# A change to a kernel

A Trainium2 kernel in raw Bass. Each change is traced through the code before it is run; then its result is given, and at the end why.

## The inputs

From the reference program:

~~~python
D_MODEL = 1024
BATCH = 1
SEQ = 512
DEPTH = 2
DEC_BATCH = 8
DEC_SEQ = 1
PAST_LEN = 1024
PAGE_SIZE = 128
N_EVEN = (DEPTH + 1) // 2
N_ODD = DEPTH // 2
A_WIDTH = D_MODEL // 2
DH_A = 128
H_A = A_WIDTH // DH_A
DK_B = 128
DV_B = 128
H_B = (D_MODEL // 2) // DK_B
PROJ_SPLITS = (A_WIDTH, 2 * A_WIDTH, 3 * A_WIDTH, 3 * A_WIDTH + H_B * DK_B,
               3 * A_WIDTH + 2 * H_B * DK_B, 3 * A_WIDTH + 2 * H_B * DK_B + H_B * DV_B)
N_PROJ = 3 * A_WIDTH + 2 * H_B * DK_B + 2 * H_B * DV_B
DILATED = ((128, 1), (512, 4), (2048, 16))
W_MAX = 2048
Q_BLOCK = 128
NUM_BUCKETS = 32
MAX_DISTANCE = 2048
HGRN_CHUNK = 64
POOL_WINDOWS = (2, 4, 8, 16)
POOL_GROUP = D_MODEL // 4
POOL_KEEP = 15
N_GROUPS = 4
EXPERTS_PER_GROUP = 8
N_EXPERTS = 32
TOP_K = 2
D_EXPERT = 512
MOE_BLOCK = 128
MOE_BLOCK_SMALL = 8
EPS = 1e-6
kernel_name = 'hybrid_dilated_hgrn2_pool_hmoe_step'
_drawn_inputs = setup_inputs
def setup_inputs(seed: int = 0) -> dict:
    key = jax.random.key(seed)
    ks = jax.random.split(key, 23)
    f32 = jnp.float32
    l_buf = min(W_MAX, PAST_LEN)
    def nrm(k, shape, scale):
        return jax.random.normal(k, shape, f32) * scale
    return {
        'x_prompt': nrm(ks[0], (BATCH, SEQ, D_MODEL), 1.0),
        'x_sample': nrm(ks[1], (DEC_BATCH, DEC_SEQ, D_MODEL), 1.0),
        'cache_win_k': nrm(ks[2], (N_EVEN, DEC_BATCH, l_buf, H_A, DH_A), 1.0),
        'cache_win_v': nrm(ks[3], (N_EVEN, DEC_BATCH, l_buf, H_A, DH_A), 1.0),
        'state_hgrn': nrm(ks[4], (N_EVEN, DEC_BATCH, H_B, DK_B, DV_B), 0.3),
        'state_pool': nrm(ks[5], (N_ODD, DEC_BATCH, POOL_KEEP, D_MODEL), 1.0),
        'rel_bias': nrm(ks[6], (NUM_BUCKETS, H_A), 0.5),
        'norm_mix': 1.0 + nrm(ks[7], (DEPTH, D_MODEL), 0.05),
        'norm_ffn': 1.0 + nrm(ks[8], (DEPTH, D_MODEL), 0.05),
        'norm_final': 1.0 + nrm(ks[9], (D_MODEL,), 0.05),
        'w_in': nrm(ks[10], (N_EVEN, D_MODEL, N_PROJ), D_MODEL ** -0.5),
        'w_out': nrm(ks[11], (N_EVEN, A_WIDTH + H_B * DV_B, D_MODEL), (A_WIDTH + H_B * DV_B) ** -0.5),
        'hgrn_lb': nrm(ks[12], (N_EVEN + 1, H_B * DK_B), 0.5),
        'hgrn_gnorm': 1.0 + nrm(ks[13], (N_EVEN, DV_B), 0.05),
        'pool_w': nrm(ks[14], (N_ODD, len(POOL_WINDOWS), POOL_GROUP, POOL_GROUP), POOL_GROUP ** -0.5),
        'pool_scale': 1.0 + nrm(ks[15], (N_ODD, D_MODEL), 0.05),
        'moe_wg_group': nrm(ks[16], (DEPTH, D_MODEL, N_GROUPS), D_MODEL ** -0.5),
        'moe_bg_group': nrm(ks[17], (DEPTH, N_GROUPS), 0.01),
        'moe_wg_exp': nrm(ks[18], (DEPTH, D_MODEL, N_EXPERTS), D_MODEL ** -0.5),
        'moe_bg_exp': nrm(ks[19], (DEPTH, N_EXPERTS), 0.01),
        'moe_w1': nrm(ks[20], (DEPTH, N_EXPERTS, D_MODEL, D_EXPERT), D_MODEL ** -0.5),
        'moe_w3': nrm(ks[21], (DEPTH, N_EXPERTS, D_MODEL, D_EXPERT), D_MODEL ** -0.5),
        'moe_w2': nrm(ks[22], (DEPTH, N_EXPERTS, D_EXPERT, D_MODEL), D_EXPERT ** -0.5),
    }
def setup_inputs(seed=0):
    import zlib
    import numpy as np
    out = dict(_drawn_inputs(seed))
    spreads = {}
    factors = {'moe_bg_group': 3.428, 'moe_bg_exp': 2.817}
    for name, (base, spread) in spreads.items():
        noise = np.random.default_rng([zlib.crc32(name.encode()), seed]).standard_normal(out[name].shape)
        drawn = base * np.exp(spread * noise) if base else spread * noise
        out[name] = __import__('jax').numpy.asarray(drawn.astype(out[name].dtype))
    for name, factor in factors.items():
        out[name] = (out[name] * factor).astype(out[name].dtype)
    return out
~~~

## The kernel

This version passes the check below. Parts that the changes do not touch are left out, as marked.

~~~python
from contextlib import ExitStack
import numpy as np
import concourse.bass as bass
from concourse import mybir
ALU = mybir.AluOpType
ACT = mybir.ActivationFunctionType
F32 = mybir.dt.float32
I32 = mybir.dt.int32
U32 = mybir.dt.uint32
AX = mybir.AxisListType
P = 128
D = 1024
KC = D // P
SEQ = 512
NT = SEQ // P
NB = 8
TILES = NT + 1
TOK = SEQ + NB
HEADS = 4
# ... lines 20 to 23 left out
NG = 4
EPG = 8
NE = 32
FE = 512
FC = FE // P
CAP = 64
NOV = 2 * TOK // (CAP + 1)
YROWS = TOK
NOWHERE = 4096
PAIRS = NE // 2
# ... lines 34 to 36 left out
PIECE = 4096
ZEROS = 4096
RING = 6
# ... lines 40 to 44 left out
KEEP = 15
# ... lines 46 to 50 left out
def shape_constants():
# ... lines 52 to 54 left out
    def columns(dist):
        dist = np.asarray(dist)
        ok = dist >= 0
        d = np.where(ok, dist, 0)
        mult = sum(((d % s == 0) & (d <= w) & ok).astype(np.int32) for w, s in BRANCHES)
        out = np.zeros((BUCKETS + 1, len(d)), np.float32)
        out[bucket(d), np.arange(len(d))] = mult > 0
        out[BUCKETS] = np.where(mult > 0, np.log(np.maximum(mult, 1)), NEG)
        return out
# ... lines 64 to 83 left out
    for g, w in enumerate(WINDOWS):
        own = ((s <= t) & (t - s < w)).astype(np.float32)
        before = (P + t - s < w).astype(np.float32)
# ... lines 87 to 97 left out
def build(nc, a, outs, consts):
# ... lines 99 to 106 left out
    with ExitStack() as ctx:
        ring = ctx.enter_context(nc.sbuf_tensor("ring", [P, RING, PIECE], F32))
        ARENA = 28600
        arena = ctx.enter_context(nc.sbuf_tensor("arena", [P, ARENA], F32))
        ps = ctx.enter_context(nc.psum_tensor("ps", [P, 8, 512], F32))
        def sem(name):
            return ctx.enter_context(nc.semaphore(name))
        def at(lo, *shape):
            n = int(np.prod(shape))
            assert lo + n <= ARENA, (lo, shape)
            v = arena[:, lo:lo + n]
            if len(shape) == 1:
                return v
            names = "abcd"[:len(shape)]
            return v.rearrange(f"p ({' '.join(names)}) -> p {' '.join(names)}",
                               **{k: s for k, s in zip(names, shape)})
        def wide(ap, shape, axis):
            return ap.unsqueeze(axis).broadcast_to(shape)
# ... lines 125 to 187 left out
        OVER_SLOT = (2, 3, 4)
# ... lines 189 to 200 left out
        xgT = at(16072, KC, 2 * CAP)
        sg = at(17096, FE)
        hact = at(17608, FE)
        hactT = at(26900, FC, 2 * CAP)
        gain = [at(18120, D)]
# ... lines 206 to 215 left out
        g4 = at(R + 425, TILES, NG)
# ... lines 217 to 219 left out
        sel = at(R + 485, TILES, NG, EPG)
# ... lines 221 to 223 left out
        member = at(17112, TILES, 2, CAP)
        goes = at(19208, TILES, 2, NE)
# ... lines 226 to 232 stand in the diff
        rank_of = at(R + 1581, TILES, 2)
        gslot = at(R + 2013, PAIRS)
# ... lines 235 to 239 left out
        ovf = at(R + 1701, NOV)
# ... lines 241 to 243 left out
        oblock = at(O + 640, TILES, 2, NOV)
        ogoes = at(O + 800, TILES, 2, NOV)
        oweighs = at(O + 960, TILES, 2, NOV)
        above = at(O + 1120, TILES, 2, NOV + 1)
# ... lines 248 to 251 left out
        oxslot = at(O + 1640, NOV).bitcast(U32)
        oyslot = at(O + 1656, NOV).bitcast(U32)
        ogslot = at(O + 1672, NOV)
        osecond = at(O + 1688, NOV)
        assert THR * NE <= 288 and NOV <= 24 and CAP > NOV and PAIRS == 16
        poolc = at(22216, 3, len(WINDOWS), P)
        poolstate = at(22216 + 1536, 2, len(WINDOWS), NB)
        prev = at(23816, D)
# ... lines 260 to 267 stand in the diff
        tri = at(C + 256, P)
        NSMALL = CAP + THR + TILES + NE + 2 * TILES
# ... lines 270 to 278 left out
        eps = at(ARENA - 1, 1)
# ... lines 280 to 344 left out
        state_stored = sem("state_stored")
# ... lines 346 to 364 left out
        wo_done = sem("wo_done")
# ... lines 366 to 398 left out
        pool_in = sem("pool_in")
        mix_done = sem("mix_done")
        mixT_ready = sem("mixT_ready")
        pool_done = sem("pool_done")
        y_final = sem("y_final")
        wt_in = [sem(f"wt_in{j}") for j in range(3)]
        w1_used = sem("w1_used")
        xg_in = sem("xg_in")
        x_turned = sem("x_turned")
        xT_ready = sem("xT_ready")
        h_done = sem("h_done")
# ... lines 410 to 413 left out
        y_done = sem("y_done")
# ... lines 415 to 418 left out
        over_step = [sem(f"over_step{l}") for l in range(2)]
# ... lines 420 to 426 left out
        QB, FB, IB, QA, KA, VA, GB = range(7)
        COLUMN = {QA: 0, KA: 1, VA: 2, QB: 3, FB: 4, IB: 5, GB: 6}
        SLOT_OF = {QB: 0, VA: 1, IB: 2, FB: 3, QA: 4, KA: 5, GB: 0}
        TURNED_PARTS = (QB, FB, QA, KA)
# ... lines 431 to 434 left out
        UNIT = {what: u for u, what in enumerate(PLAN)}
# ... lines 436 to 449 left out
        def step_at(s):
            first = 2 * UNIT[VA, 0] - 1
# ... lines 452 to 466 left out
        def row_at(s):
            first = 2 * UNIT[GB, 3]
            return s - first if first <= s < first + TILES else None
        def stage_at(s):
            first = 2 * UNIT[QB, 0]
            return ((s - first) // 8, (s - first) % 8) if first <= s < first + 8 * HEADS else None
        def update_at(s):
            first = 2 * (SAMPLE0 + 2)
            return s - first if first <= s < first + NB else None
        QUERIES_AT = 2 * UNIT[KA, 0] + 1
# ... lines 477 to 484 stand in the diff
        stv = ring[:, STATE_SLOT, :].rearrange("p (b h v) -> p b h v", b=NB, h=HEADS)
# ... lines 486 to 491 left out
        def pair_rows(name, layer, i):
            return a[name][layer, bass.ds(2 * i, 2), :, :].rearrange("a (p k) f -> p a (k f)", p=P)
        def chained(eng, signal):
            n = [0]
            def link(instruction):
                n[0] += 1
                instruction.then_inc(signal, 1)
                eng.wait_ge(signal, n[0])
# ... lines 500 to 502 left out
        def _(sp):
# ... lines 504 to 514 left out
            def spread_rows(b):
                sp.dma_start(ivb[b % 4], i_rows[b:b + 1, :].partition_broadcast(P).rearrange("p a d -> p (a d)")).then_inc(iv_in, 16)
            def cache(name, half, slot):
                for b in range(NB // 2):
                    src = a[name][0, half * NB // 2 + b].rearrange("r h d -> r (h d)")
                    dst = kvv[:, slot, b]
                    for to, of in ((dst[:, 0, :], src[PAST - P:PAST, :]),
                                   (dst[0:96, 1, :], src[512:893:4, :]),
                                   (dst[96:P, 1, :], src[0:497:16, :])):
                        sp.dma_start(to, of).then_inc(ring_in[slot], 16)
# ... lines 525 to 555 left out
            for l in range(2):
                sp.dma_start(wr[:, l, :, 0:NG], a["moe_wg_group"][l].rearrange("(k p) g -> p k g", p=P)).then_inc(router_in, 16)
                sp.dma_start(wr[:, l, :, NG:], a["moe_wg_exp"][l].rearrange("(k p) g -> p k g", p=P)).then_inc(router_in, 16)
                sp.dma_start(rbias[:, l, 0:NG], a["moe_bg_group"][l:l + 1, :].partition_broadcast(P).rearrange("p a d -> p (a d)")).then_inc(router_in, 16)
                sp.dma_start(rbias[:, l, NG:], a["moe_bg_exp"][l:l + 1, :].partition_broadcast(P).rearrange("p a d -> p (a d)")).then_inc(router_in, 16)
# ... lines 561 to 564 left out
            with nc.allow_non_contiguous_dma(reason="2048 words of two norm weights, by column, once"):
                for l in range(2):
                    sp.dma_start(gain_of_router[:, l, :], a["norm_ffn"][l].rearrange("(k p) -> p k", p=P)).then_inc(router_in, 16)
# ... lines 568 to 579 stand in the diff
                for t in range(TILES):
                    n = rows_of(t)
                    src = y_rows[l].rearrange("(k r) d -> r k d", k=2)[t * P:t * P + n]
                    sp.dma_start(gat[t][0:n], src).then_inc(x_in[t], 16)
            for l in range(2):
                for j in ((0, 1, 2), (1, 2, 0))[l]:
# ... lines 586 to 590 left out
                        sp.wait_ge(o_done, NSTEP)
                    if l == 0 and j == 2:
# ... lines 593 to 602 stand in the diff
                with sp.If(n_over > 0):
                    sp.wait_ge(y_done, PAIRS * (l + 1))
                    with sp.Fori(0, NOV) as j:
                        with sp.If(n_over > j):
                            e = sp.value_load(tables[l][0:1, bass.ds(j, 1)], min_val=0, max_val=NE - 1)
                            for k, name in enumerate(("moe_w1", "moe_w3", "moe_w2")):
                                s = OVER_SLOT[k]
                                dst = w2v[:, s] if k == 2 else w1v[:, s]
                                sp.dma_start(dst, gate_rows(name, l, e)).then_inc(over_in[l], 16)
                            sp.wait_ge(over_step[l], over_count(j, ROWS))
# ... lines 613 to 625 left out
        def _(pool):
            pool.dma_start(masks, consts["c_masks"].rearrange("p (a b) -> p a b", a=4)).then_inc(masks_in, 16)
# ... lines 628 to 630 left out
            pool.dma_start(onehot[0:BUCKETS + 1], consts["c_onehot"]).then_inc(rel_in, 16)
# ... lines 632 to 634 left out
            pool.dma_start(bias_rows, wide(brow[0:HEADS], [HEADS, P, ROWW], 1)).then_inc(bias_moved, 16)
            pool.wait_ge(bias_moved, 16)
            pool.dma_start(toep, bass.AP(bias_rows.tensor, P - 1, [[ROWW - 1, P], [P * ROWW, HEADS], [1, SEQ]])).then_inc(bias_moved, 16)
            def zeroed(rows, signal):
                pool.dma_start(rows.rearrange("(a r) d -> a (r d)", r=ZEROS // D), consts["c_zero"].broadcast_to([2 * YROWS * D // ZEROS, ZEROS])).then_inc(signal, 16)
# ... lines 640 to 645 left out
            for b in range(NB):
                if b >= 2:
                    pool.wait_ge(key_scored, 2 * (b - 1))
                pool.dma_start(qrep[b % 2], q_rows[b:b + 1, :].partition_broadcast(P).rearrange("p a d -> p (a d)")).then_inc(qrep_in[b % 2], 16)
# ... lines 650 to 659 left out
            for l in range(2):
# ... lines 661 to 671 left out
                for i in range(PAIRS):
                    if i + 2 < PAIRS:
                        pool.wait_ge(x_turned, PAIRS * l + i + 2)
                        gather(l, xg, xslot[:, i + 2:i + 3], xg_in)
# ... lines 676 to 681 stand in the diff
                with pool.If(n_over > 0):
                    zeroed(y_over[l], over_xin[l])
# ... lines 684 to 686 left out
                    for j in range(NOV):
                        with pool.If(n_over > j):
                            gather(l, xg[0:CAP], oxslot[0:CAP, j:j + 1], over_xin[l])
                            pool.wait_ge(over_step[l], over_count(j, OUT))
# ... lines 691 to 700 left out
        def _(act):
            link = chained(act, act_chain)
            act.dma_start(gain0, a["norm_mix"][0:1, :].partition_broadcast(P).rearrange("p a d -> p (a d)")).then_inc(gain_in, 16)
            act.dma_start(at(C, 384), consts["c_square"]).then_inc(consts_in, 16)
            act.dma_start(small, consts["c_small"]).then_inc(consts_in, 16)
            def mean_root(i, t, x_, junk_):
                n = rows_of(t)
                r_ = rms[i % 2][0:n, t:t + 1]
                link(nc.scalar.activation(junk_[0:n], x_, ACT.Square, accum_out=r_))
                nc.scalar.activation(r_, r_, ACT.Sqrt, bias=eps[0:n], scale=1.0 / D).then_inc(root[i % 2], 1)
            PART = {QA: (qT, ACT.Copy), KA: (kT, ACT.Copy), QB: (qbT, ACT.Copy), FB: (fT, ACT.Sigmoid),
                    VA: (vtok, ACT.Copy), IB: (ib, ACT.Copy), GB: (gb, ACT.Copy)}
            def evacuate(unit, half=0):
# ... lines 714 to 717 left out
                if c == QB:
                    if m >= 2:
                        act.wait_ge(q_ready, m - 1)
                    cols = slice(half * HALF, (half + 1) * HALF)
                    nc.scalar.activation(eq[m % 2][:, cols], ps[:, piece % 2, 0:HALF], ACT.Exp, scale=-1.0)
                    nc.scalar.activation(dst[:, m, cols], ps[:, piece % 2, 0:HALF], fn).then_inc(piece_out, 1)
                elif c in TURNED_PARTS:
                    if unit == UNIT[QA, 0]:
                        act.wait_ge(q_ready, HEADS)
                    nc.scalar.activation(dst[:, m, half * HALF:(half + 1) * HALF], ps[:, piece % 2, 0:HALF], fn).then_inc(piece_out, 1)
# ... lines 728 to 731 left out
                    nc.scalar.activation(partial[0:32], ps[0:32, piece % 2, :], ACT.Copy)
                    nc.scalar.activation(partial[64:96], ps[64:96, piece % 2, :], ACT.Copy).then_inc(piece_out, 1)
# ... lines 734 to 740 stand in the diff
                    mean_root(0, t, xin[t][0:rows_of(t)], junk)
                if t:
# ... lines 743 to 830 left out
            for u in range(UNITS + 1):
# ... lines 832 to 842 left out
                if 1 <= m <= NSTEP and m % NT == 0:
                    act.wait_ge(state_ready, m)
                    h = m // NT - 1
                    act.dma_start(s_prompt[0, 0, h], state[:, h, :]).then_inc(state_stored, 16)
# ... lines 847 to 850 left out
                if u == UNIT[GB, NT]:
# ... lines 852 to 854 left out
                    nc.scalar.activation(hroot, hms, ACT.Sqrt).then_inc(act_step, 1)
                attend(s)
                if u == SAMPLE0 + 4:
                    act.wait_ge(snorm_ready, 2)
                    nc.scalar.activation(sroot, sms, ACT.Sqrt).then_inc(act_step, 1)
# ... lines 860 to 894 left out
            def experts(l):
# ... lines 896 to 914 left out
                def mixed_columns(t, half):
                    act.wait_ge(mix_done, 2 * t + half + 1)
                    if t and half == 0:
                        act.wait_ge(pool_done, t)
# ... lines 919 to 921 left out
                if l == 0:
                    late = TILE_ORDER[0].index(NT)
                    for u in range(TILES + 1):
# ... lines 925 to 927 left out
                        if u == late:
                            act.wait_ge(wo_done, 2 * u + 2)
# ... lines 930 to 936 left out
                else:
# ... lines 938 to 941 left out
                    for u in range(TILES + 2):
                        if u < TILES:
                            mixed_columns(u, 0)
                            mixed_columns(u, 1)
                            if u == NT - 1:
                                act.dma_start(p_prompt[0, 0], hall[P - KEEP:P, u, :]).then_inc(pooled_stored, 16)
                            if u == NT:
                                act.dma_start(p_sample[0].rearrange("b t d -> (b t) d"), hall[0:NB, u, :]).then_inc(pooled_stored, 16)
                                act.dma_start(gain[0], a["norm_final"].rearrange("(a d) -> a d", a=1).partition_broadcast(P).rearrange("p a d -> p (a d)")).then_inc(router_in, 16)
                        if u + 1 < TILES:
                            pool_root(u + 1)
                        if 0 <= u - 1 < TILES:
                            act.wait_ge(x_added, TILES + u)
                            mean_root(3, u - 1, x[0:rows_of(u - 1), u - 1, :], spare)
                            turned_rows(u - 1)
                        if 0 <= u - 2 < TILES:
# ... lines 958 to 972 stand in the diff
                    act.wait_ge(y_done, PAIRS * l + i + 1)
                    if not first:
                        act.wait_ge(y_stored, 16 * (PAIRS - 1) * l + 16 * i)
                    scale = gslot[:, i:i + 1] if first else gslot[:, bass.ds(i, 1)]
                    nc.scalar.activation(yst, ps[:, 5:7, :].rearrange("p a b -> p (a b)"), ACT.Copy,
                                         scale=scale).then_inc(y_out, 1)
                act.wait_ge(gates_ready, l + 1)
                act.wait_ge(own_ready, l + 1)
                pair(0, True)
                with act.Fori(1, PAIRS) as i:
                    pair(i, False)
                act.wait_ge(tables_ready, l + 1)
                n_over = act.value_load(tables[l][0:1, NOV:NOV + 1], min_val=0, max_val=NOV)
                with act.If(n_over > 0):
                    act.wait_ge(over_map[l], MAP_READY)
                    with act.Fori(0, NOV) as j:
                        with act.If(n_over > j):
                            act.wait_ge(over_step[l], over_count(j, PRODUCTS))
                            nc.scalar.activation(sg[0:CAP], ps[0:CAP, 2, :], ACT.Silu).then_inc(over_step[l], 1)
                            act.wait_ge(over_step[l], over_count(j, ROWS))
                            nc.scalar.activation(oyst[0:CAP, :], ps[0:CAP, 5:7, :].rearrange("p a b -> p (a b)"),
                                                 ACT.Copy, scale=ogslot[0:CAP, bass.ds(j, 1)]).then_inc(over_step[l], 1)
# ... lines 995 to 998 left out
                    act.nop()
# ... lines 1000 to 1006 stand in the diff
                if u < TILES:
                    act.wait_ge(moe_added, TILES + u + 1)
                    mean_root(4, u, x[0:rows_of(u), u, :], spare)
# ... lines 1010 to 1019 left out
            act.wait_ge(state_stored, 16 * HEADS)
            act.wait_ge(snew_stored, 16)
        @block.vector
        def _(dve):
            link = chained(dve, dve_chain)
            V = nc.vector
            def normed_rows(i, p, t, x_, gain_, to):
                n = rows_of(t)
                r_ = rms[i % 2][0:n, t:t + 1]
# ... lines 1029 to 1031 left out
            V.memset(eps, EPS).then_inc(eps_ready, 1)
# ... lines 1033 to 1040 left out
            V.tensor_tensor(lbl, lbl, wide(lbs, [P, 2, HEADS], 1), ALU.subtract).then_inc(lbl_ready, 1)
# ... lines 1042 to 1044 left out
            V.tensor_copy(relrep[0:BUCKETS + 1], wide(relx[0:BUCKETS + 1, :], [BUCKETS + 1, NB, HEADS], 1)).then_inc(rel_ready, 1)
# ... lines 1046 to 1271 left out
            def sample_attended():
                dve.wait_ge(sample_step, ATTENDED)
                for g in range(2):
                    r_ = slice(64 * g, 64 * g + 32)
                    V.tensor_copy(dheads[r_], ps[r_, 1, :]).then_inc(decode_step, 1)
# ... lines 1277 to 1301 left out
            def add_mix(l, p, t):
                n = rows_of(t)
                if l == 0:
                    dve.wait_ge(wo_done, WO_NEEDED[p])
# ... lines 1306 to 1310 left out
                else:
                    dve.wait_ge(pool_done, p + 1)
                    b = 4
                V.tensor_tensor(x[0:n, t, :], x[0:n, t, :], ps[0:n, b:b + 2, :].rearrange("p a b -> p (a b)"), ALU.add).then_inc(x_added, 1)
            def experts(l):
# ... lines 1316 to 1319 left out
                def roots_of_rows(p):
                    t = TILE_ORDER[l][p]
                    r_ = rms[1][0:rows_of(t), t:t + 1]
                    dve.wait_ge(root[1], TILES * l + p + 1)
                    V.reciprocal(r_, r_).then_inc(r_ready, 1)
                def route(p):
# ... lines 1326 to 1331 left out
                    V.scalar_tensor_tensor(lg[0:n, t, :], ps[0:n, 2, 0:NG + NE], rms[1][0:n, one], rbias[0:n, l, :], ALU.mult, ALU.add).then_inc(lg_ready, 1)
# ... lines 1333 to 1356 left out
                    V.tensor_tensor(goes[:, t], oh[:, t], wide(place_of[:, t, :], [P, 2, NE], 2), ALU.mult)
                    dve.wait_ge(mem_ready, g + 1)
                def first_members(p):
                    t = TILE_ORDER[l][p]
# ... lines 1361 to 1367 stand in the diff
                    rank = ps[:, RANK_BANK[p], t * NE:(t + 1) * NE]
                    link(V.tensor_tensor(ohr, oh[:, t], wide(rank, [P, 2, NE], 1), ALU.mult))
                    link(V.tensor_reduce(rank_of[:, t, :], ohr, AX.X, ALU.add))
                    V.tensor_tensor(member[:, t], wide(iota64, [P, 2, CAP], 1), wide(rank_of[:, t, :], [P, 2, CAP], 2),
                                    ALU.is_equal).then_inc(member_ready, 1)
                def columns(i, at_first):
                    dve.wait_ge(x_turned, PAIRS * l + i + 1)
                    if not at_first:
                        dve.wait_ge(h_done, PAIRS * l + i)
                    b = ROWS_BANK[l] if at_first else 0
                    V.tensor_tensor(xgT, ps[:, b:b + 2, :].rearrange("p a (k c) -> p (a k) c", k=4),
                                    wide(gain_of_rows[:, l, :], [P, KC, 2 * CAP], 2), ALU.mult).then_inc(xT_ready, 1)
                if l == 0:
                    for u in range(TILES + 3):
# ... lines 1382 to 1384 left out
                        if u == 1:
                            sample_columns()
                            dve.wait_ge(router_in, 16 * 12)
                            V.tensor_tensor(wr.rearrange("p l k e -> p (l k) e"), wr.rearrange("p l k e -> p (l k) e"),
                                            wide(gain_of_router.rearrange("p l k -> p (l k)"), [P, 2 * KC, NG + NE], 2), ALU.mult).then_inc(wr_ready, 1)
# ... lines 1390 to 1402 left out
                else:
                    def pooled_rows(t):
                        if t == 0:
                            dve.wait_ge(pool_in, 16 * (4 + NG))
                        normed_rows(2, t, t, x[0:rows_of(t), t, :], gain[0], hall[0:rows_of(t), t, :]).then_inc(pooled_in, 1)
# ... lines 1408 to 1450 left out
                V.tensor_tensor(weighs, oh, wide(gates, [P, TILES, 2, NE], 3), ALU.mult).then_inc(weighs_ready, 1)
# ... lines 1452 to 1459 left out
                V.tensor_copy(tables[l][:, 0:NOV], ovf).then_inc(tables_ready, 1)
                dve.wait_ge(gates_summed, l + 1)
                V.tensor_copy(gslot, ps[:, 7, 0:PAIRS]).then_inc(gates_ready, 1)
                def gated(i, first):
                    dve.wait_ge(silu_ready, PAIRS * l + i + 1)
                    if not first:
                        dve.wait_ge(hact_turned, PAIRS * l + i)
                    V.tensor_tensor(hact, sg, ps[:, 3, :], ALU.mult).then_inc(hact_ready, 1)
                    dve.wait_ge(hact_turned, PAIRS * l + i + 1)
                    if not first:
                        dve.wait_ge(y_done, PAIRS * l + i)
                    V.tensor_copy(hactT.rearrange("p k c -> p (k c)"), ps[:, 4, :]).then_inc(hactT_ready, 1)
                dve.wait_ge(hn_stored[l], 16 * TILES)
                for k in range(2):
                    last = V.tensor_tensor(own[k], wide(member[:, :, k, :], [P, TILES, 2, CAP], 2),
                                           wide(oh[:, :, k, NE - 2:], [P, TILES, 2, CAP], 3), ALU.mult)
                link(last)
                V.tensor_tensor(own[0], own[0], own[1], ALU.add).then_inc(own_ready, 1)
                gated(0, True)
# ... lines 1479 to 1488 stand in the diff
                V.tensor_copy(memT[:, SEQ:TOK], ps[:, 7, 0:NB]).then_inc(memT_ready, 1)
                n_over = dve.value_load(tables[l][0:1, NOV:NOV + 1], min_val=0, max_val=NOV)
                gated(PAIRS - 1, False)
                with dve.If(n_over > 0):
# ... lines 1493 to 1509 left out
                    V.tensor_tensor(oweighs, oblock, wide(gates, [P, TILES, 2, NOV], 3), ALU.mult).then_inc(over_map[l], 1)
# ... lines 1511 to 1518 left out
                    with dve.Fori(0, NOV) as j:
                        with dve.If(n_over > j):
                            dve.wait_ge(over_step[l], over_count(j, TURNED))
                            V.tensor_tensor(xgT[:, :, 0:CAP], ps[:, 0, :].rearrange("p (k c) -> p k c", k=KC),
                                            wide(gain_of_rows[:, l, :], [P, KC, CAP], 2), ALU.mult).then_inc(over_step[l], 1)
                            dve.wait_ge(over_step[l], over_count(j, SILU))
                            V.tensor_tensor(hact[0:CAP], sg[0:CAP], ps[0:CAP, 3, :], ALU.mult).then_inc(over_step[l], 1)
                            dve.wait_ge(over_step[l], over_count(j, ACT_TURNED))
                            V.tensor_copy(hactT[:, :, 0:CAP], ps[:, 4, 0:FC * CAP].rearrange("p (k c) -> p k c", k=FC)).then_inc(over_step[l], 1)
# ... lines 1528 to 1536 left out
            for u in range(TILES + 1):
# ... lines 1538 to 1542 left out
                if t >= 0:
                    if t == 0:
                        dve.wait_ge(router_in, 16 * 13)
                    normed_rows(4, t, t, x[0:rows_of(t), t, :], gain[0], x[0:rows_of(t), t, :]).then_inc(y_final, 1)
        @block.tensor
        def _(pe):
# ... lines 1549 to 1559 left out
            def project(unit, part):
                c, m = PLAN[unit]
                slot = SLOT_OF[c]
                turned = c in TURNED_PARTS
                piece = upto(unit - 1) + (part if turned else 0)
                if part == 0:
                    pe.wait_ge(ring_in[slot], GB_IN if c == GB else 16)
# ... lines 1567 to 1570 left out
                for k in range(KC) if turned else range(part * KC // 2, (part + 1) * KC // 2):
# ... lines 1572 to 1574 left out
                    elif m == NT:
                        r_ = slice(64 * (k % 2), 64 * (k % 2) + 32)
# ... lines 1577 to 1785 left out
            def project_out(p, c):
# ... lines 1787 to 1799 left out
                for k in range(KC):
# ... lines 1801 to 1803 left out
                    else:
                        r_ = slice(64 * (k % 2), 64 * (k % 2) + 32)
                        last = T.matmul(ps[r_, b + c, :], catT[:, k, TOK - 32:TOK], w1v[:, WOUT_SLOT + c, k, :],
                                        start=(k < 2), stop=(k >= KC - 2))
                last.then_inc(wo_done, 1)
            def pick_out():
# ... lines 1810 to 1812 left out
                last.then_inc(wo_done, 1)
# ... lines 1814 to 1841 left out
            def maps(t):
# ... lines 1843 to 1847 left out
                for g in range(NG):
                    if g % 2 == 0:
                        pe.wait_ge(mixT_ready, 2 * t + g // 2 + 1)
                    for k in range(2):
# ... lines 1852 to 1870 stand in the diff
                def turn_h(p):
                    t = TILE_ORDER[l][p]
# ... lines 1873 to 1881 left out
                    for k in range(KC):
# ... lines 1883 to 1894 left out
                def before(p):
# ... lines 1896 to 1919 left out
                def rows_of_first(p):
# ... lines 1921 to 1926 left out
                            pe.wait_ge(mixT_ready, 2 * TILES)
                    pe.wait_ge(hn_ready, TILES * l + p + 1)
# ... lines 1929 to 1935 stand in the diff
                def gate_sums():
                    pe.wait_ge(weighs_ready, l + 1)
                    for half in range(2):
                        for t in range(TILES):
                            for k in range(2):
                                last = T.matmul(ps[half * CAP:(half + 1) * CAP, 7, 0:PAIRS], member[:, t, k, :], weighs[:, t, k, half:NE:2],
                                                start=(t == 0 and k == 0), stop=(t == TILES - 1 and k == 1))
                    last.then_inc(gates_summed, 1)
                def over_sums():
                    for c, of in enumerate((ogoes, oweighs)):
# ... lines 1946 to 1997 left out
                def turn(i):
                    pe.wait_ge(xg_in, 16 * (PAIRS - 1) * l + 16 * i)
                    pe.wait_ge(xT_ready, PAIRS * l + i)
# ... lines 2001 to 2013 stand in the diff
                        turn(i + 1)
                    pe.wait_ge(hact_ready, PAIRS * l + i + 1)
                    if not first:
                        pe.wait_ge(hactT_ready, PAIRS * l + i)
# ... lines 2018 to 2028 stand in the diff
                    if tiles[0] == NT:
                        pe.wait_ge(memT_ready, 2 * l + 1)
                    for t in tiles:
                        n = rows_of(t)
                        c = (t % NT) * P
                        last = T.transpose(ps[:, 7, c:c + n], own[0][0:n, t].rearrange("p a c -> p (a c)"), ident[0:n, 0:n])
                    last.then_inc(mem_turned, 1)
                def rows_of_last(t):
# ... lines 2037 to 2039 left out
                    for c in range(2):
# ... lines 2041 to 2054 stand in the diff
                    pe.wait_ge(over_map[l], MAPPED)
                    over_sums()
                    with pe.Fori(0, NOV) as j:
                        with pe.If(n_over > j):
                            pe.wait_ge(over_in[l], 48 * j + 48)
                            pe.wait_ge(over_xin[l], 16 * j + 32)
                            pe.sem_inc(over_seen, 1)
                            for k in range(KC):
# ... lines 2063 to 2077 stand in the diff
                    pe.nop()
                with pe.Else():
# ... lines 2080 to 2087 left out
_INS = ["x_prompt", "x_sample", "cache_win_k", "cache_win_v", "state_hgrn", "state_pool", "rel_bias", "norm_mix",
        "norm_ffn", "norm_final", "w_in", "w_out", "hgrn_lb", "hgrn_gnorm", "pool_w", "pool_scale", "moe_wg_group",
# ... lines 2090 to 2092 left out
def kernel(**inputs):
# ... lines 2094 to 2098 left out
    arrays, a, consts = {}, {}, {}
# ... lines 2100 to 2103 left out
    for name, v in shape_constants().items():
        arrays[name] = v
        consts[name] = nc.dram_tensor(name, v.shape, _mybir.dt.from_np(v.dtype), kind="ExternalInput").ap()
# ... lines 2107 to 2110 left out
~~~

## The check

Each version is built for the chip and then run in the instruction-level simulator with its race detector on. The run must end, and the outputs must be finite and agree with the reference within bounds. A version can fail by a data race, a semaphore race, a deadlock, NaN or inf, wrong values, a read of memory that it has not written, or a refusal by the build. The simulator fills memory that was never written with NaN and refuses most reads of bytes that still belong to an earlier tile.

## Change 1, to the kernel above

~~~diff
--- before.py
+++ after.py
@@ -226,7 +226,7 @@
         weighs = at(19528, TILES, 2, NE)
         iota_below = at(19848, CAP)
         rank_below = at(19912, TILES, 2)
-        first = [at(lo, TILES, 2, CAP) for lo in (26900, 3072)]
+        first = at(26900, TILES, 2, CAP)
         xslot = at(R + 1485, PAIRS).bitcast(U32)
         yslot = at(R + 1501, PAIRS).bitcast(U32)
         ohr = at(R + 1517, 2, NE)
@@ -260,8 +260,11 @@
         mixT = at(24840, KC, P)
         pscale = at(25864, D)
         poolw = at(0, NG, 2, 256)
-        spare = at(26900, D)
-        ecmp = at(2048, NOV, NE)
+        spare = at(16072, D)
+        probe = at(26900, 1)
+        ecmp = at(26900, NOV, NE)
+        fourth = [at(lo, PIECE) for lo in (0, 22216)]
+        TURNS = 4
         C = 28000
         ident = at(C, P)
         ones = at(C + 128, P)
@@ -477,8 +480,12 @@
         DECODE0 = 2 * UNIT[GB, 0] + 2
         def upto(unit):
             return sum(2 if c in TURNED_PARTS else 1 for c, m in PLAN[:unit + 1])
-        def piece_slot(half, j):
-            return 2 * j + half
+        def slot_at(i, j):
+            return (3 * i + j) % 4 if i < TURNS else j
+        def weights(slot, half):
+            return fourth[half] if slot == 3 else ring[:, 2 * slot + half, :]
+        def landed(l, i, j, more):
+            return 16 * ((PAIRS + 1) * l + i + 1 + more)
         w1v = ring[:, :, :].rearrange("p s (k f) -> p s k f", k=KC)
         w2v = ring[:, :, :].rearrange("p s (k d) -> p s k d", k=FC)
         kvv = ring[:, :, :].rearrange("p s (b t c) -> p s b t c", b=NB // 2, t=2)
@@ -568,12 +575,15 @@
                     sp.dma_start(gain_of_rows[:, l, :], a["norm_ffn"][l].rearrange("(p k) -> p k", p=P)).then_inc(router_in, 16)
             sp.wait_ge(cat_ready, 2)
             sp.dma_start(x[0:NB, NT, :], x_rows(NT)).then_inc(xs_in, 16)
-            def load(l, i, j, before):
+            def load(l, i, j, slot, before):
                 if before is not None:
-                    sp.wait_ge((w1_used, h_done, y_done)[j], before)
-                s = piece_slot(0, j)
-                name = ("moe_w1", "moe_w3", "moe_w2")[j]
-                sp.dma_start(ring[:, s:s + 2, :], pair_rows(name, l, i)).then_inc(wt_in[j], 16)
+                    sp.wait_ge((w1_used, h_done, y_done)[before[0]], before[1])
+                rows = pair_rows(("moe_w1", "moe_w3", "moe_w2")[j], l, i)
+                if slot == 3:
+                    for half in range(2):
+                        sp.dma_start(fourth[half], rows[:, half, :]).then_inc(wt_in[j], 16)
+                else:
+                    sp.dma_start(ring[:, 2 * slot:2 * slot + 2, :], rows).then_inc(wt_in[j], 16)
             def load_results(l):
                 sp.wait_ge(w1_used, PAIRS * (l + 1))
                 sp.wait_ge(y_stored, 16 * (PAIRS - 1) * (l + 1))
@@ -593,10 +603,16 @@
                         sp.wait_ge(wo_done, 2 * TILES + 1)
                     if l == 1 and j == 0:
                         sp.wait_ge(gat_used, TILES)
-                    load(l, 0, j, None if l == 0 else PAIRS)
-                with sp.Fori(1, PAIRS) as i:
+                    load(l, 0, j, j, None if l == 0 else (j, PAIRS))
+                if l == 1:
+                    sp.wait_ge(pool_done, TILES)
+                load(l, 1, 0, 3, None)
+                for n in range(4, 3 * (TURNS + 1)):
+                    i, j = n // 3, n % 3
+                    load(l, i, j, slot_at(i, j), ((n - 4) % 3, PAIRS * l + (n - 4) // 3 + 1))
+                with sp.Fori(TURNS + 1, PAIRS) as i:
                     for j in range(3):
-                        load(l, i, j, PAIRS * l + i)
+                        load(l, i, j, j, (j, PAIRS * l + i))
                 load_results(l)
                 sp.wait_ge(tables_ready, l + 1)
                 n_over = sp.value_load(tables[l][0:1, NOV:NOV + 1], min_val=0, max_val=NOV)
@@ -676,6 +692,15 @@
                     if i + 1 < PAIRS:
                         pool.wait_ge(y_out, PAIRS * l + i + 1)
                         scatter(y_rows[l], yst, yslot[:, i:i + 1], y_stored)
+                    if l == 0 and i == TURNS - 1:
+                        pool.wait_ge(y_done, TURNS)
+                        pool.wait_ge(state_stored, 16 * HEADS)
+                        pool.dma_start(at(22216, 1536 + 64), consts["c_pool"]).then_inc(pool_in, 16)
+                        pool.dma_start(prev[0:NB * KEEP], a["state_pool"][0].rearrange("b r d -> (b r) d")).then_inc(pool_in, 16)
+                        pool.dma_start(pscale, a["pool_scale"].partition_broadcast(P).rearrange("p a d -> p (a d)")).then_inc(pool_in, 16)
+                        pool.dma_start(gain[0], a["norm_mix"][1:2, :].partition_broadcast(P).rearrange("p a d -> p (a d)")).then_inc(pool_in, 16)
+                        for g in range(NG):
+                            pool.dma_start(poolw[:, g], a["pool_w"][0, g].rearrange("(k p) c -> p k c", p=P)).then_inc(pool_in, 16)
                 pool.wait_ge(y_stored, 16 * (PAIRS - 1) * (l + 1))
                 pool.wait_ge(tables_ready, l + 1)
                 n_over = pool.value_load(tables[l][0:1, NOV:NOV + 1], min_val=0, max_val=NOV)
@@ -734,7 +759,7 @@
                 else:
                     nc.scalar.activation(dst[:, m, :], ps[:, piece % 2, :], ACT.Silu if (c, m) == (GB, NT - 1) else fn).then_inc(piece_out, 1)
             act.wait_ge(eps_ready, 1)
-            link(nc.scalar.activation(spare[:, 0:1], eps, ACT.Sqrt))
+            link(nc.scalar.activation(probe, eps, ACT.Sqrt))
             for t in range(TILES + 1):
                 if t < TILES:
                     act.wait_ge(x_in[t], 16)
@@ -958,15 +983,6 @@
                             scaled_rows(u - 2)
                 act.wait_ge(mem_ready, TILES * (l + 1))
                 nc.scalar.activation(dexp, dexp, ACT.Exp).then_inc(gexp_ready, 1)
-                if l == 0:
-                    act.wait_ge(wo_done, 2 * TILES + 1)
-                    act.wait_ge(state_stored, 16 * HEADS)
-                    act.dma_start(at(22216, 1536 + 64), consts["c_pool"]).then_inc(pool_in, 16)
-                    act.dma_start(prev[0:NB * KEEP], a["state_pool"][0].rearrange("b r d -> (b r) d")).then_inc(pool_in, 16)
-                    act.dma_start(pscale, a["pool_scale"].partition_broadcast(P).rearrange("p a d -> p (a d)")).then_inc(pool_in, 16)
-                    act.dma_start(gain[0], a["norm_mix"][1:2, :].partition_broadcast(P).rearrange("p a d -> p (a d)")).then_inc(pool_in, 16)
-                    for g in range(NG):
-                        act.dma_start(poolw[:, g], a["pool_w"][0, g].rearrange("(k p) c -> p k c", p=P)).then_inc(pool_in, 16)
                 def pair(i, first):
                     act.wait_ge(h_done, PAIRS * l + i + 1)
                     nc.scalar.activation(sg, ps[:, 2, :], ACT.Silu).then_inc(silu_ready, 1)
@@ -1000,7 +1016,7 @@
                 with act.Else():
                     act.nop()
                 act.nop()
-                link(nc.scalar.activation(spare[:, 0:1], eps, ACT.Sqrt))
+                link(nc.scalar.activation(probe, eps, ACT.Sqrt))
             experts(0)
             experts(1)
             for u in range(TILES + 1):
@@ -1361,7 +1377,7 @@
                     dve.wait_ge(rank_done, TILES * l + p + 1)
                     rank = ps[:, RANK_BANK[p], t * NE:t * NE + 2]
                     link(V.scalar_tensor_tensor(rank_below[:, t, :], mem[:, t, 0:2], -BELOW, rank, ALU.mult, ALU.add))
-                    V.tensor_tensor(first[l][:, t], wide(iota_below, [P, 2, CAP], 1), wide(rank_below[:, t, :], [P, 2, CAP], 2),
+                    V.tensor_tensor(first[:, t], wide(iota_below, [P, 2, CAP], 1), wide(rank_below[:, t, :], [P, 2, CAP], 2),
                                     ALU.is_equal).then_inc(member_ready, 1)
                 def members(p):
                     t = TILE_ORDER[l][p]
@@ -1479,10 +1495,13 @@
                 columns(1, False)
                 dve.wait_ge(mem_turned, 2 * l + 1)
                 V.tensor_copy(memT[:, 0:SEQ], ps[:, 7, :]).then_inc(memT_ready, 1)
+                with dve.Fori(1, PAIRS // 2) as i:
+                    gated(i, False)
+                    columns(i + 1, False)
                 if l == 0:
                     dve.wait_ge(pool_in, 16 * (4 + NG))
                     link(V.tensor_tensor(poolw, poolw, wide(pscale.rearrange("p (g c) -> p g c", g=NG), [P, NG, 2, 256], 2), ALU.mult))
-                with dve.Fori(1, PAIRS - 1) as i:
+                with dve.Fori(PAIRS // 2, PAIRS - 1) as i:
                     gated(i, False)
                     columns(i + 1, False)
                 dve.wait_ge(mem_turned, 2 * l + 2)
@@ -1852,19 +1871,21 @@
                         last = T.matmul(ps[0:n, 4 + g // 2, (g % 2) * 256:(g % 2 + 1) * 256], mixT[:, 2 * g + k, 0:n],
                                         poolw[:, g, k, :], start=(k == 0), stop=(k == 1))
                 last.then_inc(pool_done, 1)
-            def products(j, slots):
+            def products(j, pieces):
+                mats = [w.rearrange("p (k f) -> p k f", k=KC) for w in pieces]
                 for k in range(KC):
-                    for half, slot in enumerate(slots):
+                    for half, w in enumerate(mats):
                         r_ = slice(half * CAP, (half + 1) * CAP)
-                        last = T.matmul(ps[r_, 2 + j, :], xgT[:, k, r_], w1v[:, slot, k, :],
+                        last = T.matmul(ps[r_, 2 + j, :], xgT[:, k, r_], w[:, k, :],
                                         start=(k == 0), stop=(k == KC - 1))
                 return last
-            def results(halves):
+            def results(pieces):
+                mats = [w.rearrange("p (k d) -> p k d", k=FC) for w in pieces]
                 for c in range(2):
                     for k in range(FC):
-                        for half in halves:
+                        for half, w in enumerate(mats):
                             r_ = slice(half * CAP, (half + 1) * CAP)
-                            last = T.matmul(ps[r_, 5 + c, :], hactT[:, k, r_], w2v[:, piece_slot(half, 2), k, c * 512:(c + 1) * 512],
+                            last = T.matmul(ps[r_, 5 + c, :], hactT[:, k, r_], w[:, k, c * 512:(c + 1) * 512],
                                             start=(k == 0), stop=(k == FC - 1))
                 return last
             def experts(l):
@@ -1929,7 +1950,7 @@
                     pe.wait_ge(member_ready, 2 * TILES * l + FIRST_AT[p])
                     for k in range(KC):
                         last = T.matmul(ps[:, ROWS_BANK[l] + k // 4, (k % 4) * P:(k % 4 + 1) * P], hall[0:n, t, k:D:KC],
-                                        first[l][0:n, t].rearrange("p a c -> p (a c)"), start=(p == 0 and k % 4 == 0),
+                                        first[0:n, t].rearrange("p a c -> p (a c)"), start=(p == 0 and k % 4 == 0),
                                         stop=(p == TILES - 1), skip_group_check=True)
                     if p == TILES - 1:
                         last.then_inc(x_turned, 1)
@@ -2001,13 +2022,13 @@
                     for k in range(KC):
                         last = T.transpose(ps[:, k // 4, (k % 4) * P:(k % 4 + 1) * P], xg[:, k:D:KC], ident)
                     last.then_inc(x_turned, 1)
-                def pair(i, first, last):
+                def pair(i, first, last, slots, more):
                     pe.wait_ge(xT_ready, PAIRS * l + i + 1)
                     if not first:
                         pe.wait_ge(hact_ready, PAIRS * l + i)
                     for j in range(2):
-                        pe.wait_ge(wt_in[j], 16 * PAIRS * l + 16 * i + 16)
-                        products(j, (piece_slot(0, j), piece_slot(1, j))).then_inc((w1_used, h_done)[j], 1)
+                        pe.wait_ge(wt_in[j], landed(l, i, j, more[j]))
+                        products(j, [weights(slots[j], half) for half in range(2)]).then_inc((w1_used, h_done)[j], 1)
                         if first and j == 0:
                             gate_sums()
                     if not last:
@@ -2018,11 +2039,11 @@
                     for k in range(FC):
                         t_ = T.transpose(ps[:, 4, k * P:(k + 1) * P], hact[:, k:FE:FC], ident)
                     t_.then_inc(hact_turned, 1)
-                    pe.wait_ge(wt_in[2], 16 * PAIRS * l + 16 * i + 16)
+                    pe.wait_ge(wt_in[2], landed(l, i, 2, more[2]))
                     pe.wait_ge(hactT_ready, PAIRS * l + i + 1)
                     if not first:
                         pe.wait_ge(y_out, PAIRS * l + i)
-                    results((0, 1)).then_inc(y_done, 1)
+                    results([weights(slots[2], half) for half in range(2)]).then_inc(y_done, 1)
                 def turn_members(tiles):
                     pe.wait_ge(own_ready, l + 1)
                     pe.wait_ge(gates_ready, l + 1)
@@ -2041,14 +2062,17 @@
                         last = T.matmul(ps[0:n, LAST_BANK[t] + c, :], memT[:, t * P:t * P + n], yst[:, c * 512:(c + 1) * 512],
                                         start=True, stop=True)
                     last.then_inc(last_done, 1)
-                pair(0, True, False)
-                turn_members(range(NT))
-                with pe.Fori(1, PAIRS - 1) as i:
-                    pair(i, False, False)
+                base, all_landed = (0, 1, 2), (1, 1, 1)
+                for i in range(TURNS):
+                    pair(i, i == 0, False, [slot_at(i, j) for j in range(3)], [int(i >= j + 1) for j in range(3)])
+                    if i == 0:
+                        turn_members(range(NT))
+                with pe.Fori(TURNS, PAIRS - 1) as i:
+                    pair(i, False, False, base, all_landed)
                 turn_members((NT,))
                 pe.wait_ge(tables_ready, l + 1)
                 n_over = pe.value_load(tables[l][0:1, NOV:NOV + 1], min_val=0, max_val=NOV)
-                pair(PAIRS - 1, False, True)
+                pair(PAIRS - 1, False, True, base, all_landed)
                 with pe.If(n_over > 0):
                     pe.wait_ge(y_out, PAIRS * (l + 1))
                     pe.wait_ge(memT_ready, 2 * l + 2)
@@ -2063,15 +2087,15 @@
                                 last = T.transpose(ps[:, 0, k * CAP:(k + 1) * CAP], xg[0:CAP, k:D:KC], ident[0:CAP, 0:CAP])
                             last.then_inc(over_step[l], 1)
                             pe.wait_ge(over_step[l], over_count(j, COLUMNS))
-                            products(0, OVER_SLOT[0:1])
-                            products(1, OVER_SLOT[1:2]).then_inc(over_step[l], 1)
+                            products(0, [ring[:, OVER_SLOT[0], :]])
+                            products(1, [ring[:, OVER_SLOT[1], :]]).then_inc(over_step[l], 1)
                             pe.wait_ge(over_step[l], over_count(j, GATED))
                             pe.sem_inc(over_seen, 1)
                             for k in range(FC):
                                 last = T.transpose(ps[:, 4, k * CAP:(k + 1) * CAP], hact[0:CAP, k:FE:FC], ident[0:CAP, 0:CAP])
                             last.then_inc(over_step[l], 1)
                             pe.wait_ge(over_step[l], over_count(j, ACT_COLUMNS))
-                            results((0,)).then_inc(over_step[l], 1)
+                            results([ring[:, OVER_SLOT[2], :]]).then_inc(over_step[l], 1)
                             pe.wait_ge(over_step[l], over_count(j, OUT))
                         with pe.Else():
                             pe.nop()
~~~

### Trace

1. The hunks in order.
 - `first` becomes one buffer at 26900, 5*2*64 = 640 words, for both layers.
 - `spare` moves to 16072. `probe` is new at 26900. `ecmp` moves from 2048 to 26900. `fourth` is two 4096-word pieces at 0 and 22216. `TURNS = 4`.
 - `slot_at`, `weights` and `landed` replace `piece_slot`.
 - `load` takes a slot and a pair of (semaphore, value). Slot 3 uses two DMAs on `wt_in[j]`.
 - SP loads load 3 early, then loads 4 to 14 unrolled, then loops from pair 5.
 - The `pool_in` loads move from Activation to Pool, after pair 3.
 - Activation uses `probe` for its small Sqrt.
 - Vector moves the `poolw` scaling between two loops.
 - TensorE takes weight pieces by slot and unrolls pairs 0 to 3. The overflow path passes ring pieces.

2. Slots. With n = 3i + j, `slot_at` gives n % 4 below n = 12. Pair 0 uses 0,1,2. Pair 1 uses 3,0,1. Pair 2 uses 2,3,0. Pair 3 uses 1,2,3. Pair 4 returns to 0,1,2. Slot 3 holds n = 3, 7, 11, one for each j, so each `wt_in[j]` gets exactly one extra 16 per layer.

3. Landed totals. For j=0, pair 0 adds 16 (total 16) and pair 1 adds 32 (total 48). `landed(0,1,0,1)` = 16*3 = 48. For j=1, pair 2 brings 16+16+32 = 64, and `landed(0,2,1,1)` = 64. For j=2, pair 3 brings 80, and the formula gives 16*5 = 80. Pair 15 expects 16*17 = 272, which is one layer's total. Layer 1 begins at 272 and its first wait is 288. The final totals agree.

4. Reuse of slots. Load n waits for consumption of n-4. n=4 waits `w1_used` >= 1, n=5 waits `h_done` >= 1, n=6 waits `y_done` >= 1, and n=7 waits `w1_used` >= 2, which is load 3 consumed. n=12 goes to slot 0, last held by n=8 (pair 2, j=2), and waits `y_done` >= 3. n=14 waits on n=10 (pair 3, j=1), `h_done` >= 4. In the loop at i=5, j=0 waits `w1_used` >= 5, which is n=12 consumed. At i=15, j=2 waits `y_done` >= 15. The overwrite order of the slots closes. TensorE order supports these counts, since MATMULs complete in program order.

5. Can the partial counts in `wt_in[0]` be met by the wrong DMA? SP issues `load(l, 0, 0, 0, ...)`, which adds 16 to `wt_in[0]`. It then issues `load(l, 1, 0, 3, None)`, two more DMAs on the same semaphore. The printed waits between are on `o_done` and `wo_done` for layer 0 and, for layer 1, on `pool_done`. None depends on the first weight DMA landing. Three DMAs carrying 48 increments can be in flight while TensorE stands at `wt_in[0]` >= 16.

6. The Trainium skill's page on DMA says that each of up to 16 engines posts its own +1, that completion is not FIFO per issuing engine, and that two in-flight DMAs sharing a semaphore can satisfy the earlier threshold before the earlier transfer has landed. If 10 engines finish load 0 and 6 of those also finish a half of load 3, the count is 16 with 6 engines of load 0 outstanding. TensorE would then read `ring[:, 0:2, :]` early.

7. Does the old code have the same overlap? There, pair 1's j=0 load waited for `w1_used` >= 1, signalled by matmuls that follow TensorE's wait for 16. Only one DMA per `wt_in[j]` was outstanding, so the old protocol closes the question that the new one opens.

8. The other semaphores. Load 4 adds to `wt_in[1]` after `w1_used` >= 1. TensorE increments `w1_used` before it waits for `wt_in[1]` >= 16, so load 1 may still be outstanding. Load 5 adds to `wt_in[2]` after `h_done` >= 1, while TensorE waits for `wt_in[2]` >= 16 only later. Load 7 waits `w1_used` >= 2, but load 4 on the same `wt_in[1]` is waited for only after that. All three semaphores have the overlap. From pair 5 onward, the same-j wait makes the semaphore single-outstanding again.

9. Is `fourth` free when load 3 writes it? Layer 0 reaches it after `wo_done` >= 2*TILES+1 = 11, which covers the output projection. The removed Activation block also waited `state_stored` >= 64 before writing 22216 and onward, 18120 and 0. That wait now sits on Pool only, after `y_done` >= 4, and SP's printed lines do not carry it. The address of `state` and lines 586 to 590 are left out, so a conflict with the s_prompt stores is possible but not established. For layer 1, `pool_done` >= TILES covers the matmul reads of `mixT` and `poolw`.

10. The pool inputs. Pool waits `y_done` >= 4, after pair 3's results, which are slot 3's last read (n=11). The loads into 0..2047, 22216..24839 and 25864..26887 then follow the reads of `fourth`. Pool reaches this after pair 3's scatter, with `y_out` 4 already needed. Vector runs `gated` for pairs 1 to 7 before waiting `pool_in` >= 128, so `y_done` 4 is reachable and no cycle appears. The gather for a later pair does not block it.

11. `first` at 26900..27539 overlaps `hactT` at 26900..27411. Layer 1 writes `first` during routing, after layer 0's `hactT` reads ended before the results were stored. `ecmp`, 16*32 = 512 words at 26900, follows `first`. Its ordering against the TensorE reads lies in left-out lines, and the same holds for some neighbours of `spare` at 16072. `probe` keeps the address that the old `spare[:, 0:1]` had.

12. The operands. Both `fourth` pieces are SBUF views of 4096 words and split to 8 by 512 and 4 by 1024 as the ring pieces do. `rows[:, half, :]` has [128, 4096] on both sides. TensorE reads them legally. The overflow lists hold one piece each, so only half 0 is written, as before.

13. Weighing. The counts and slot reuse are coherent, and no deadlock appears. The fault met first is at the first expert pair: the wait `wt_in[0]` >= 16 can be met by increments of load 0 or of load 3, and nothing orders them. This is present in both layers on every build. The possible `state` conflict is ranked below it because its lines are unseen. The forecast is a semaphore race, with some doubt whether the detector treats one issuing queue as ordered.

Verdict before the run: it fails with a semaphore race (chance of passing: 22 in 100).

### Result

The version failed with a semaphore race.

~~~text
SemaphoreRace: PE (I-5180) waits for semaphore $228 wt_in0 >= 16, which can be met by SP (I-165) (incremented it to 16) and also by SP (I-171) (incremented it to 48): on hardware the wait may pass after either.
~~~

## Trying a fix

Steps 5, 6 and 8 found it: I-165 is load 0 (`wt_in0` to 16), I-171 the second half of load 3 (to 48). SP must await each preceding same-`j` load. Step 9's dropped `state_stored` guard likely matters for 22216 onward, so it returns on SP.

~~~diff
--- before.py
+++ after.py
@@ -607,7 +607,10 @@
                 if l == 1:
                     sp.wait_ge(pool_done, TILES)
+                sp.wait_ge(state_stored, 16 * HEADS)
+                sp.wait_ge(wt_in[0], landed(l, 0, 0, 0))
                 load(l, 1, 0, 3, None)
                 for n in range(4, 3 * (TURNS + 1)):
                     i, j = n // 3, n % 3
+                    sp.wait_ge(wt_in[j], landed(l, i - 1, j, int(i > j + 1)))
                     load(l, i, j, slot_at(i, j), ((n - 4) % 3, PAIRS * l + (n - 4) // 3 + 1))
                 with sp.Fori(TURNS + 1, PAIRS) as i:
~~~

Each new increment now follows the full landing of the earlier load on its semaphore, so it is ordered after what TensorE's wait counts. The totals for `j` 0 run 16, 48, 64, 80. SP waits only for DMAs already issued, and Activation issues the state stores independently, so no cycle shows. No semaphore is added. Unseen neighbours of `fourth`, `spare`, `first` and `ecmp` may still hide a data race. Chance of passing: 74 in 100.

The patched version passed the check.

The pass confirms that ordering each same-`j` increment behind the counted landing closes the race (the patched version was not run on a chip). It gives up part of the prefetch overlap: none of the loads n = 3 to 14 can start before load n-3 has landed. "SP must await" overstates it: another ordering or separate semaphores could serve. The `state_stored` wait guesses at left-out lines and was never tested alone, so its need is unproven.

## Why change 1 failed

The deciding rule is in the Trainium skill's DMA page: engines post their increments separately, so two DMAs in flight on one semaphore can fill an earlier threshold. Formerly the next same-`j` load waited for `w1_used`, `h_done` or `y_done`, signalled after TensorE's landing wait. The page reports stale data on trn2 from this pattern, so a chip could read unfinished `ring` weights (this kernel on a chip: not run).

The trace in hindsight. Steps 5, 6 and 8 decided it, and step 7 rightly named what protected the passing kernel: one outstanding DMA per `wt_in[j]`. The totals 48, 64, 80, 272 and 288 recount correctly.

The first result settles the doubt in step 13: one issuing queue does not excuse the shared semaphore. The `state_stored` doubt of step 9 rested on left-out lines. The patched version adds that wait together with the landing waits, so its pass does not show that a conflict existed. It keeps the placement of `ecmp` and `spare` from step 11, and the simulator raised nothing there. In that step, "`ecmp` ... follows `first`" was a guess.

To carry over. When a prefetch is made deeper by rotating buffers, check that each completion semaphore still has only one load outstanding before its wait, or that its wait takes the total of all the loads outstanding, or that a later load is issued only after the earlier one has landed. Correct totals do not show this, however the semaphores and the buffers are indexed.
